# A change to a kernel

A Trainium2 kernel in Tile. Each change is traced through the code before it is run; then its result is given, and at the end why.

## The inputs

From the reference program:

~~~python
D_MODEL = 1024
BATCH = 1
SEQ = 1024
DEPTH = 2
DEC_BATCH = 1
DEC_SEQ = 32
PAST_LEN = 128
CHUNK = 64
N_A = DEPTH // 2
N_B = DEPTH - N_A
D_MIX = D_MODEL
CONV_W = 3
N_HEADS = 16
HEAD_DIM = D_MODEL // N_HEADS
D_ATT = N_HEADS * HEAD_DIM
D_FF = 2816
Q_BLOCK = 128
EPS = 1e-6
kernel_name = "yoco_shortconv_fox_convffn_step"
_drawn_inputs = setup_inputs
def setup_inputs(seed: int = 0) -> dict:
    key = jax.random.key(seed)
    ks = jax.random.split(key, 24)
    f32 = jnp.float32
    nrm = lambda k, shape, s: jax.random.normal(k, shape, f32) * s
    gain = lambda k, shape: 1.0 + 0.01 * jax.random.normal(k, shape, f32)
    w_kv = nrm(ks[9], (D_MODEL, 2 * D_ATT + N_HEADS), D_MODEL ** -0.5)
    w_kv = w_kv.at[:, 2 * D_ATT:].multiply(0.1)
    return {
        "x_prompt": nrm(ks[0], (BATCH, SEQ, D_MODEL), 1.0),
        "x_sample": nrm(ks[1], (DEC_BATCH, DEC_SEQ, D_MODEL), 1.0),
        "state_conv_a": nrm(ks[2], (N_A, DEC_BATCH, CONV_W - 1, D_MIX), 1.0),
        "state_ffn_conv": nrm(ks[3], (DEPTH, DEC_BATCH, CONV_W - 1, 2 * D_FF), 1.0),
        "cache_k": nrm(ks[4], (DEC_BATCH, PAST_LEN, N_HEADS, HEAD_DIM), 1.0),
        "cache_v": nrm(ks[5], (DEC_BATCH, PAST_LEN, N_HEADS, HEAD_DIM), 1.0),
        "cache_logf": jax.nn.log_sigmoid(4.0 + 0.1 * jax.random.normal(ks[6], (DEC_BATCH, PAST_LEN, N_HEADS), f32)),
        "a_norm": gain(ks[7], (N_A, D_MODEL)),
        "w_a_in": nrm(ks[8], (N_A, D_MODEL, 3 * D_MIX), D_MODEL ** -0.5),
        "a_conv_w": nrm(ks[10], (N_A, CONV_W, D_MIX), CONV_W ** -0.5),
        "w_a_out": nrm(ks[11], (N_A, D_MIX, D_MODEL), D_MIX ** -0.5),
        "kv_norm": gain(ks[12], (D_MODEL,)),
        "w_kv": w_kv,
        "b_f": 4.0 + 0.1 * jax.random.normal(ks[13], (N_HEADS,), f32),
        "b_norm": gain(ks[14], (N_B, D_MODEL)),
        "w_q": nrm(ks[15], (N_B, D_MODEL, D_ATT), D_MODEL ** -0.5),
        "w_o": nrm(ks[16], (N_B, D_ATT, D_MODEL), D_ATT ** -0.5),
        "ffn_norm": gain(ks[17], (DEPTH, D_MODEL)),
        "w_ffn_up": nrm(ks[18], (DEPTH, D_MODEL, 2 * D_FF), D_MODEL ** -0.5),
        "ffn_conv_w": nrm(ks[19], (DEPTH, CONV_W, 2 * D_FF), CONV_W ** -0.5),
        "w_ffn_down": nrm(ks[20], (DEPTH, D_FF, D_MODEL), D_FF ** -0.5),
        "final_norm": gain(ks[21], (D_MODEL,)),
    }
def setup_inputs(seed=0):
    import zlib
    import numpy as np
    out = dict(_drawn_inputs(seed))
    spreads = {}
    factors = {'cache_logf': 200.0,
     'a_norm': 3.829,
     'kv_norm': 157.76,
     'b_norm': 200.0,
     'ffn_norm': 26.765,
     'final_norm': 163.425,
     'cache_k': 29.063,
     'cache_v': 37.474}
    for name, (base, spread) in spreads.items():
        noise = np.random.default_rng([zlib.crc32(name.encode()), seed]).standard_normal(out[name].shape)
        drawn = base * np.exp(spread * noise) if base else spread * noise
        out[name] = __import__('jax').numpy.asarray(drawn.astype(out[name].dtype))
    for name, factor in factors.items():
        out[name] = (out[name] * factor).astype(out[name].dtype)
    return out
~~~

## The kernel

This version passes the check below. Parts that the changes do not touch are left out, as marked.

~~~python
from contextlib import ExitStack, contextmanager
from itertools import zip_longest
import numpy as np
import concourse.bass as bass
import concourse.bacc as bacc
import concourse.tile as tile
from concourse import mybir
from concourse.bass_utils import run_bass_kernel_spmd
from concourse.masks import make_identity
F32 = mybir.dt.float32
BF = mybir.dt.bfloat16
F32R = mybir.dt.float32r
AF = mybir.ActivationFunctionType
OP = mybir.AluOpType
D = 1024
SEQ = 1024
DEC = 32
PAST = 128
HEADS = 16
HD = 64
DFF = 2816
EPS = 1e-6
TT = SEQ + DEC
S0 = SEQ
# ... lines 25 to 31 stand in the diff
NF = DFF // 128
NP = HEADS // 2
# ... lines 34 to 43 stand in the diff
        return [(slice(*c), slice(*c))]
    return [(slice(a, b), slice(a + i * before - less, b + i * before - less)) for a, b, i in cut if a < b]
class Net:
    def __init__(self, ctx, tc, a):
        self.tc, self.nc, self.a = tc, tc.nc, a
        self.xp = ctx.enter_context(tc.tile_pool(name="xp", bufs=3 * NK))
        self.np_ = ctx.enter_context(tc.tile_pool(name="np", bufs=1))
        self.wp = ctx.enter_context(tc.tile_pool(name="wp", bufs=2))
        self.cp = ctx.enter_context(tc.tile_pool(name="cp", bufs=1))
        self.sm = ctx.enter_context(tc.tile_pool(name="sm", bufs=2))
        self.ps = ctx.enter_context(tc.tile_pool(name="ps", bufs=1, space=bass.MemoryType.PSUM))
        self.dr = ctx.enter_context(tc.tile_pool(name="dr", bufs=1, space=bass.MemoryType.DRAM))
        self.wide = True
        self.turn = 0
        self.xd = self.dr.tile([NK, 128, TT], F32, name="xd")
        self.last = []
        self.ready = []
    def keep(self, name, shape=None, dt=F32):
        return self.xp.tile(shape or [128, TT], dt, name=name, tag="x")
    def slot(self, name, shape=None, dt=F32, tag="slot", bufs=None):
        return self.ph.tile(shape or [128, TT], dt, name=name, tag=tag, **({"bufs": bufs} if bufs else {}))
    def temp(self, name):
        return self.slot(name, None, F32, *self.temps)
    @contextmanager
    def phase(self, bufs, temps=("slot", None)):
        self.temps = temps
# ... lines 70 to 76 stand in the diff
        tag = WIDE[self.turn % len(WIDE)]
        self.turn += 1
        return self.bank(tag)
    def const(self, name, src, shape):
        t = self.cp.tile(shape, F32, name=name)
        self.nc.sync.dma_start(t, src)
        return t
# ... lines 84 to 89 stand in the diff
        nc.vector.memset(self.ones, 1.0)
        self.epst = self.cp.tile([128, 1], F32, name="epst")
# ... lines 92 to 103 stand in the diff
            nc.scalar.activation(h[:, i:j], raw[:, i:j], AF.Copy)
            nc.vector.tensor_sub(l[:, i:j], raw[:, i:j], h[:, i:j].bitcast(F32))
        return h, l
    def split(self, src, name, gain=None, keep=True, cuts=((slice(0, TT), slice(0, TT)),)):
        nc = self.nc
        h, l = ((self.keep if keep else self.slot)(name + i, dt=F32R) for i in "hl")
        for d, p in cuts:
            if gain is None:
                self.high = nc.scalar.activation(h[:, d], src[:, p], AF.Copy)
                nc.vector.tensor_sub(l[:, d], src[:, p], h[:, d].bitcast(F32))
            else:
                self.high = nc.scalar.activation(h[:, d], src[:, p], AF.Copy, scale=gain)
                nc.vector.scalar_tensor_tensor(l[:, d], src[:, p], gain, h[:, d].bitcast(F32),
                                               op0=OP.mult, op1=OP.subtract)
        return h, l
    def chain(self, ps, w, xs, c, ks=None):
        nc = self.nc
        n = len(xs)
        for i in ks or range(n):
            (xh, xl), (wh, wl) = xs[i], w[i]
            nc.tensor.matmul(ps, wh, xh[:, c[0]:c[1]], start=(i == 0), stop=False)
            nc.tensor.matmul(ps, wh, xl[:, c[0]:c[1]], start=False, stop=False)
            nc.tensor.matmul(ps, wl, xh[:, c[0]:c[1]], start=False, stop=(i == n - 1))
# ... lines 127 to 134 stand in the diff
        return ps
    def unit(self, src, xs, dst, before=0):
        nc = self.nc
        h, l = self.ready.pop(0) if self.ready else self.weights(src)
        w = [(h[:, k], l[:, k]) for k in range(NK)]
        if self.fresh:
            for t, c in zip(self.outer(w, xs, CH), CH):
                for p, d in spread(c, before):
                    nc.scalar.activation(dst[:, d], t[:, p.start - c[0]:p.stop - c[0]], AF.Copy)
            self.raws.append((dst, before))
            self.fresh -= 1
            if not self.fresh:
                self.settle()
            return
        for c in CH:
            ps = self.dbank()[:, :c[1] - c[0]]
            self.chain(ps, w, xs, c)
            for p, d in spread(c, before):
                nc.vector.tensor_mul(dst[:, d], ps[:, p.start - c[0]:p.stop - c[0]], self.rs[:, p])
    def settle(self):
        for r, c in self.rstd(self.acc):
            for t, before in self.raws:
                for p, d in spread(c, before):
                    self.nc.vector.tensor_mul(t[:, d], t[:, d], r[:, p.start - c[0]:p.stop - c[0]])
# ... lines 159 to 167 left out
    def rstd(self, acc, cuts=CH):
# ... lines 169 to 171 left out
        for c in cuts:
            cs = slice(*c)
            ps = self.dbank()[:, :c[1] - c[0]]
            nc.tensor.matmul(ps, self.ones, acc[:, cs], start=True, stop=True)
            nc.scalar.activation(e[:, cs], ps, AF.Sqrt, bias=self.epst, scale=1.0 / D)
            nc.vector.tensor_scalar(w[:, cs], ps, -0.5 / D, -0.5 * EPS, op0=OP.mult, op1=OP.add)
            nc.vector.reciprocal(out[:, cs], e[:, cs])
            nc.vector.tensor_mul(e[:, cs], out[:, cs], out[:, cs])
            nc.vector.tensor_mul(e[:, cs], e[:, cs], w[:, cs])
            nc.vector.scalar_tensor_tensor(out[:, cs], e[:, cs], 1.5, out[:, cs], op0=OP.add, op1=OP.mult)
            yield out[:, cs], c
    def finish(self, units, acts, x):
        nc, g = self.nc, len(acts)
        ws = [self.weights(u, keep=True) for u in units]
        acc = self.np_.tile([128, TT], F32, name="acc")
        norm = self.rstd(acc, ENDS)
        for c in ENDS:
            cs, n = slice(*c), c[1] - c[0]
# ... lines 190 to 196 stand in the diff
            r, _ = next(norm)
            per = 2
            for m in range(0, NK, per):
                y = self.keep("y", [128, per, n])
                for i in range(per):
                    gain = self.gain[:, 5, m + i:m + i + 1]
                    if c is ENDS[-1] and m + per < NK:
                        nc.vector.scalar_tensor_tensor(y[:, i], x[m + i][:, cs], gain, r, op0=OP.mult, op1=OP.mult)
                    else:
                        nc.scalar.activation(y[:, i], x[m + i][:, cs], AF.Copy, scale=gain)
                        nc.gpsimd.tensor_mul(y[:, i], y[:, i], r)
                nc.sync.dma_start(self.a["o_y"][m:m + per, :, cs].rearrange("m p c -> p m c"), y)
    def halo(self, u, st):
        v = bass.AP(tensor=u.tensor, offset=u.offset, ap=[u.ap[0], [SEQ + PAD, 2], [1, PAD]])
        self.nc.gpsimd.tensor_copy(v, st.rearrange("p (a b) -> p a b", b=2))
    def tail(self, dst, u):
        v = bass.AP(tensor=u.tensor, offset=u.offset + SEQ, ap=[u.ap[0], [PAD + DEC, 2], [1, PAD]])
# ... lines 214 to 221 left out
    def down(self, units, acts, x, done=None):
        for _ in self.down_steps(units, acts, x, done):
            pass
    def down_steps(self, units, acts, x, done=None):
# ... lines 226 to 242 left out
    def normed(self, x, name, gain, first=False):
        acc = self.np_.tile([128, TT], F32, name="acc")
        parts = {}
        def f(m):
            parts[m] = self.split(x[m], name, None if gain is None else self.gain[:, gain, m:m + 1],
                                  cuts=[(slice(*c),) * 2 for c in (CH if first and m == 0 else ((0, TT),))])
# ... lines 249 to 251 left out
    def pipeline(self, n, group, make, down, done):
        acts, pend = [], None
        first = n % group
        groups = [list(range(first))] if first else []
        groups += [list(range(i, i + group)) for i in range(first, n, group)]
        for gi, g in enumerate(groups):
            mine = []
            for j, i in enumerate(g):
                mine.append(make(i))
                if j == 0 and pend and not (gi == len(groups) - 1):
                    down(*pend, None)
                    pend = None
            if pend:
                down(*pend, None)
            pend = (gi, mine)
        down(*pend, done)
    def convs(self, state, taps, n):
        t = self.slot("cv", [128, 11, n])
        st, cw, out = (t[:, i:j].rearrange("p i n -> p (i n)").rearrange("p (n i) -> p n i", n=n)
# ... lines 271 to 274 left out
    def mixer(self, x, parts, done):
        a, nc = self.a, self.nc
        xs = [parts[k] for k in range(NK)]
        st, cw, out = self.convs(a["st_a"], a["cw_a"], NK)
# ... lines 279 to 297 left out
    def ffn(self, l, x, parts, done):
        a, nc = self.a, self.nc
        xs = [parts[k] for k in range(NK)]
        st, cw, out = self.convs(a["st_f"][l], a["cw_f"][l], 2 * NF)
# ... lines 302 to 309 left out
        def make(t):
            g = up(t)
            v = up(NF + t) if self.fresh else None
# ... lines 313 to 316 left out
            return self.split(v, "act", keep=False, cuts=spread((0, TT), PAD, PAD))
        def down(gi, acts, done):
            u = gi * 4 - 2 if gi else 0
            (self.down if done or gi < NF // 4 else self.finish)(a["w_down"][l, u:u + len(acts)], acts, x,
                                                                 *([done] if done else []))
        self.pipeline(NF, 4, make, down, done)
        nc.sync.dma_start(a["o_conv_f"][l], out)
    def masks(self):
# ... lines 325 to 333 stand in the diff
        raw = self.keep("wfr", [128, NK, H])
        nc.sync.dma_start(raw, a["w_f"])
        nc.vector.tensor_mul(raw, raw, self.gain[:, 2, :, None].to_broadcast([128, NK, H]))
        w = self.keep("wf", [128, NK, 48], F32R)
        nc.vector.memset(w.bitcast(F32), 0.0)
        nc.scalar.activation(w[:, :, 0:H], raw, AF.Copy)
# ... lines 340 to 346 stand in the diff
        z = self.keep("z", [H, TT])
        low = self.keep("zl", [H, TT])
        for t in CH:
            n = t[1] - t[0]
            ps = self.bank("s")
            for k, (xh, xl) in enumerate(xs):
                nc.tensor.matmul(ps[:48, :n], w[:, k], xh[:, t[0]:t[1]], start=(k == 0), stop=False)
                nc.tensor.matmul(ps[:48, :n], w[:, k], xl[:, t[0]:t[1]], start=False, stop=(k == NK - 1))
            nc.scalar.activation(low[:, t[0]:t[1]], ps[32:32 + H, :n], AF.Copy)
            nc.vector.tensor_add(z[:, t[0]:t[1]], ps[:H, :n], low[:, t[0]:t[1]])
            nc.vector.tensor_mul(z[:, t[0]:t[1]], z[:, t[0]:t[1]], self.rs[:H, t[0]:t[1]])
        yield
        ps = self.bank("s")[:, :nb * H].rearrange("p (b h) -> p b h", h=H)
        for b in range(NK + 1):
            n = min(128, TT - b * 128)
            nc.tensor.transpose(ps[:n, b], z[:, b * 128:b * 128 + n], self.ident[:H, :H])
        for rows, bs in ((128, slice(0, NK)), (ls, slice(NK, NK + 1))):
# ... lines 364 to 385 left out
        for _ in range(3):
# ... lines 387 to 389 left out
        nc.tensor.matmul(loc, tri, run, start=True, stop=True)
# ... lines 391 to 407 left out
        yield
        yield
        for src, dst, old in ((ek, self.kb, self.cb), (eq, self.qb, None)):
            t = self.keep("er", [4 * H, TT])
            for b0 in range(0, NK + 1, 4):
                ps = self.bank("s")
                n = min(512, TT - b0 * 128)
                for b in range(b0, min(NK + 1, b0 + 4)):
                    m = min(128, TT - b * 128)
                    nc.tensor.transpose(ps[:4 * H, (b - b0) * 128:(b - b0) * 128 + m],
                                        src[:m, b].rearrange("p h r -> p (h r)"), self.ident[:m, :m])
                if b0 + 4 > NK and old is not None:
                    nc.tensor.transpose(ps[:4 * H, 128:256], src[:, NK + 1].rearrange("p h r -> p (h r)"), self.ident)
                    told = self.keep("er2", [4 * H, PAST])
# ... lines 422 to 434 stand in the diff
        lo = dst.rearrange("p b (x c) -> p b x c", c=64)[:, :, 1:3]
# ... lines 436 to 546 stand in the diff
    def mix(self, s, j, probs, direct=None):
        nc = self.nc
        half = ORDER.index(j) % 2
# ... lines 550 to 566 stand in the diff
                    if kt > 2 * j + q:
                        continue
                    nc.tensor.transpose(ps[:, n:n + 128], probs[q][:, kt * 128:(kt + 1) * 128], self.ident)
                    n += 128
            pt = self.slot("pt", [128, 1024], F32R, "pt", 3)
            nc.scalar.activation(pt[:, :n], ps[:, :n], AF.Copy)
            nc.vector.tensor_sub(pt[:, 512:512 + n], ps[:, :n], pt[:, :n].bitcast(F32))
# ... lines 574 to 582 stand in the diff
        t = self.slot("ot", [128, 512], F32, "ot", 2)
        m = n * len(starts)
        nc.scalar.activation(t[own, :m], ob[other, :m], AF.Copy)
        nc.vector.tensor_add(t[own, :m], ob[own, :m], t[own, :m])
        if direct:
            for k, c in enumerate(starts):
                ks = slice(k * n, (k + 1) * n)
                oh, ol = (d[own, c:c + n] for d in direct)
                nc.scalar.activation(oh, t[own, ks], AF.Copy)
                nc.vector.tensor_sub(ol, t[own, ks], oh.bitcast(F32))
            return
        hi = self.slot("oh", [128, 512], F32R, "oh", 1)
        nc.scalar.activation(hi[own, :m], t[own, :m], AF.Copy)
        nc.vector.tensor_sub(t[own, :m], t[own, :m], hi[own, :m].bitcast(F32))
        for k, c in enumerate(starts):
            ks = slice(k * n, (k + 1) * n)
            nc.sync.dma_start(self.oh[h // 2][own, c:c + n], hi[own, ks].bitcast(F32))
            nc.sync.dma_start(self.ol[h // 2][own, c:c + n], t[own, ks])
# ... lines 601 to 607 stand in the diff
            qa, qb = t["qa"][:, q], t["qb"][:68, q]
            for dst, ka, kb in ((ps[:DEC, :PAST], s["ca"][:, i], s["cb"][:68, i]),
# ... lines 610 to 618 stand in the diff
        pt = self.slot("spt", [128, 2, 128], F32R, "pt", 3)
        for r, c in ((128, 0), (DEC, 2 * DEC)):
            cs = slice(c, c + 2 * DEC)
            nc.scalar.activation(pt[:r, 0, cs], ps[:r, cs], AF.Copy)
            nc.vector.tensor_sub(pt[:r, 1, cs], ps[:r, cs], pt[:r, 0, cs].bitcast(F32))
        ob = self.bank("o")
# ... lines 625 to 631 stand in the diff
                    n += 1
# ... lines 633 to 658 stand in the diff
        for t, src in zip(acts, (self.oh, self.ol)):
            t = t.bitcast(F32)
            if starts is None:
                nc.sync.dma_start(t, src[p])
                continue
            nc.sync.dma_start(t[0:64], src[p][0:64])
# ... lines 665 to 715 stand in the diff
            else:
                with self.tc.issue_after(self.last[-3].ins):
                    acts = [self.gather(p) for p in ps]
            if first == 0:
                for m in range(NK):
                    x[m] = self.keep(f"x{m}")
# ... lines 722 to 738 stand in the diff
def build(ctx, tc, a):
    net = Net(ctx, tc, a)
    nc = net.nc
    net.consts()
    x = [net.keep(f"x{m}") for m in range(NK)]
    for m in range(NK):
        for c in CH if m == 0 else ((0, TT),):
            nc.sync.dma_start(x[m][:, c[0]:c[1]], a["x"][m][:, c[0]:c[1]])
            if m == 0 and c == CH[0]:
                net.ready.append(net.weights(a["w_in"][NK], cuts=((0, 2), (2, 8))))
        if m == 1:
            net.ready.append(net.weights(a["w_in"][2 * NK]))
# ... lines 751 to 777 left out
def up_units(w):
    w = np.asarray(w)
    m = w.shape[1] // 128
    return np.ascontiguousarray(w.reshape(w.shape[0] // 128, 128, m, 128).transpose(2, 1, 0, 3)).reshape(m, 128, -1)
# ... lines 782 to 791 left out
def state(s):
    s = cols(s)
    return np.ascontiguousarray(np.concatenate([np.zeros_like(s), s], axis=1).transpose(0, 2, 1))
def lay(i):
    i = {k: np.asarray(v) for k, v in i.items()}
    x = np.concatenate([i["x_prompt"][0].T, i["x_sample"][0].T], axis=1)
    wkv, wq = i["w_kv"], i["w_q"][0]
    gains = np.stack([i["a_norm"][0], i["ffn_norm"][0], i["kv_norm"], i["b_norm"][0], i["ffn_norm"][1], i["final_norm"]])
    return {
        "x": np.ascontiguousarray(x).reshape(NK, 128, TT),
        "gains": cols(gains),
        "w_in": up_units(i["w_a_in"][0]),
        "w_out": down_units(i["w_a_out"][0]),
        "st_a": state(i["state_conv_a"][0, 0]),
        "cw_a": np.ascontiguousarray(cols(i["a_conv_w"][0]).transpose(0, 2, 1)),
        "w_up": np.stack([up_units(w) for w in i["w_ffn_up"]]),
# ... lines 808 to 817 stand in the diff
        "c_f": np.ascontiguousarray(i["cache_logf"][0]),
    }
OUTS = {
    "o_y": (NK, 128, TT), "o_k": (NP, 128, TT), "o_v": (NP, 128, TT), "o_f": (SEQ + DEC, HEADS),
    "o_conv_a": (128, NK, 4), "o_conv_f": (2, 128, 2 * NF, 4),
}
def kernel(**inputs):
# ... lines 825 to 827 left out
    for n, v in ins.items():
        arrays[f"in_{n}"] = v
        args[n] = nc.dram_tensor(f"in_{n}", v.shape, mybir.dt.from_np(v.dtype), kind="ExternalInput").ap()
    for n, shape in OUTS.items():
        args[n] = nc.dram_tensor(f"out_{n}", shape, F32, kind="ExternalOutput").ap()
# ... lines 833 to 836 left out
def unlay(o):
# ... lines 838 to 842 left out
    kp, ks = tokens(o["o_k"])
    vp, vs = tokens(o["o_v"])
    fp, fs = c(o["o_f"][:SEQ]), c(o["o_f"][SEQ:])
    ca = o["o_conv_a"].transpose(2, 1, 0).reshape(4, D)
# ... lines 847 to 852 left out
~~~

## The check

Each version is built for the chip and then run in the instruction-level simulator with its race detector on. The run must end, and the outputs must be finite and agree with the reference within bounds. A version can fail by a data race, a semaphore race, a deadlock, NaN or inf, wrong values, a read of memory that it has not written, or a refusal by the build. The simulator fills memory that was never written with NaN and refuses most reads of bytes that still belong to an earlier tile. Tile gives a tile its slot at its first write; tiles of one tag take their slots in the order in which the code first writes them, while other ready work may be reordered; a deadlock over slots is found when the kernel is built.

## Change 1, to the kernel above

~~~diff
--- before.py
+++ after.py
@@ -25,7 +25,8 @@
 PAD = 2
 TC = TT + PAD
 CA = ((0, 384), (384, 768), (768, TT))
-HALF = ((slice(0, 64), slice(64, 128)), (slice(64, 128), slice(0, 64)))
+LO, HI = slice(0, 64), slice(64, 128)
+HALF = ((LO, HI), (HI, LO))
 CH = ((0, 352), (352, 704), (704, TT))
 ENDS = tuple((i, i + TT // 4) for i in range(0, TT, TT // 4))
 NK = D // 128
@@ -34,10 +35,10 @@
 SLOTS = 17
 NEG = -3.0e38
 ORDER = (0, 2, 1, 3)
-BANKS = dict(d=2, s=2, t=3, o=1)
-WIDE = ''.join(t * n for t, n in BANKS.items())
+BANKS = dict(d=(3, 512), s=(2, 1024), o=(1, 512))
+WIDE = ''.join(t * n for t, (n, _) in BANKS.items())
 AHEAD = 30
-LEAD = 11
+MATMULS = 6
 def spread(c, before, less=0):
     cut = [(max(c[0], a), min(c[1], b), i) for i, (a, b) in enumerate(((0, SEQ), (SEQ, TT)), 1)]
     if not before:
@@ -70,7 +71,8 @@
         with self.tc.tile_pool(name="ph", bufs=bufs) as self.ph:
             yield
     def bank(self, tag):
-        return self.ps.tile([128, 512], F32, name="pb_" + tag, tag=tag, bufs=BANKS[tag])
+        n, w = BANKS[tag]
+        return self.ps.tile([128, w], F32, name="pb_" + tag, tag=tag, bufs=n)
     def dbank(self):
         if not self.wide:
             return self.bank("d")
@@ -84,6 +86,9 @@
     def consts(self):
         nc, a = self.nc, self.a
         self.gain = self.const("gain", a["gains"], [128, 6, NK])
+        self.kq = self.cp.tile([128, 2, NK], F32, name="kq")
+        nc.vector.tensor_copy(self.kq[:, 0], self.gain[:, 2])
+        nc.vector.tensor_scalar(self.kq[:, 1], self.gain[:, 3], HD ** -0.5, None, op0=OP.mult)
         self.ident = self.cp.tile([128, 128], F32, name="ident")
         make_identity(nc, self.ident)
         self.ones = self.cp.tile([128, 128], F32, name="ones")
@@ -92,12 +97,15 @@
         nc.vector.memset(self.epst, EPS)
     def weights(self, src, gain=None, keep=False, cuts=((0, 8),)):
         nc = self.nc
-        raw = self.wp.tile([128, NK, 128], F32, name="wraw")
+        raw = self.wp.tile([128, NK, 128], F32, name="wraw", bufs=1)
         src = src.rearrange("p (k c) -> p k c", c=128)
         for i, j in cuts:
             nc.sync.dma_start(raw[:, i:j], src[:, i:j])
         if gain is not None:
-            nc.gpsimd.tensor_mul(raw, raw, self.gain[:, gain, :, None].to_broadcast([128, NK, 128]))
+            n = 128 // len(gain)
+            for i, g in enumerate(gain):
+                cs = slice(i * n, (i + 1) * n)
+                nc.gpsimd.tensor_mul(raw[:, :, cs], raw[:, :, cs], g[:, :, None].to_broadcast([128, NK, n]))
         h, l = (self.keep(n, [128, NK, 128], F32R) if keep else self.wp.tile([128, NK, 128], F32R, name=n)
                 for n in ("wh", "wl"))
         for i, j in cuts:
@@ -127,8 +135,7 @@
     def start(self, acc, fresh):
         self.acc, self.fresh, self.raws, self.rs = acc, fresh, [], None
     def outer(self, w, xs, cuts):
-        ps = [(self.dbank() if self.wide or len(cuts) < 3 else self.bank(t))[:, :c[1] - c[0]]
-              for c, t in zip(cuts, "ddt")]
+        ps = [self.dbank()[:, :c[1] - c[0]] for c in cuts]
         for k in range(NK):
             for t, c in zip(ps, cuts):
                 self.chain(t, w, xs, c, range(k, k + 1))
@@ -190,7 +197,7 @@
             self.turn = WIDE.index("o")
             for m in range(NK):
                 w = [tuple(t[:, i % 8] for t in ws[i // 8]) for i in range(m * g, m * g + g)]
-                ps = self.bank("dst"[m % 3])[:, :n]
+                ps = self.bank("ds"[m % 2])[:, :n]
                 self.chain(ps, w, acts, c)
                 nc.vector.tensor_add(x[m][:, cs], x[m][:, cs], ps)
                 self.square_add(x[m][:, cs], acc[:, cs], m, True)
@@ -325,9 +332,9 @@
         nc = self.nc
         jp = self.keep("jp", [128, 128], mybir.dt.int32)
         nc.gpsimd.iota(jp, pattern=[[1, 128]], base=0, channel_multiplier=-1)
-        self.mask = self.slot("mask", [128, 512], BF, "mask", 1)
+        self.mask = self.slot("mask", [128, SEQ], BF, "mask", 1)
         nc.vector.memset(self.mask, 0.0)
-        nc.vector.tensor_scalar(self.mask[:, 384:], jp, 0.0, NEG, op0=OP.is_gt, op1=OP.mult)
+        nc.vector.tensor_scalar(self.mask[:, SEQ - 128:], jp, 0.0, NEG, op0=OP.is_gt, op1=OP.mult)
     def forget(self, xs):
         nc, a = self.nc, self.a
         H, nb, ls = HEADS, NK + 2, TT - SEQ
@@ -340,7 +347,7 @@
         nc.vector.tensor_sub(w[:, :, 32:32 + H], raw, w[:, :, 0:H].bitcast(F32))
         bf = self.const("bf", a["b_f"], [128, H])
         tri = self.keep("tri", [128, 128])
-        nc.vector.tensor_scalar(tri, self.mask[:, 384:], 0.0, None, op0=OP.is_lt)
+        nc.vector.tensor_scalar(tri, self.mask[:, SEQ - 128:], 0.0, None, op0=OP.is_lt)
         nc.vector.tensor_add(tri, tri, self.ident)
         f, u, v, d, e, lf, base, c = (self.keep("f" + n, [128, nb, H]) for n in "zuvdelbc")
         nc.vector.memset(f, 0.0)
@@ -422,13 +429,12 @@
                     nc.scalar.activation(told, ps[:4 * H, 128:256], AF.Copy)
                     nc.sync.dma_start(old, told)
                 nc.scalar.activation(t[:, b0 * 128:b0 * 128 + n], ps[:4 * H, :n], AF.Copy)
-            nc.sync.dma_start(dst[:, 64:68], t)
+            nc.sync.dma_start(dst, t)
     def scratch(self):
-        self.kd, self.kb, self.qa, self.qb, self.vd, self.vs, self.cb, self.oh, self.ol = (
+        self.kb, self.qb, self.cb, self.oh, self.ol = (
             self.dr.tile(shape, F32, name=n) for n, shape in (
-                ("kd", [NP, 128, TT]), ("kbd", [HEADS, 68, TT]), ("qad", [HEADS, 128, TT]),
-                ("qbd", [HEADS, 68, TT]), ("vd", [HEADS, 128, NK, 128]), ("vsd", [NP, DEC, 256]),
-                ("cbd", [HEADS, 4, PAST]), ("ohd", [NP, 128, TT]), ("old", [NP, 128, TT])))
+                ("kbd", [HEADS, 4, TT]), ("qbd", [HEADS, 4, TT]), ("cbd", [HEADS, 4, PAST]),
+                ("ohd", [NP, 128, TT]), ("old", [NP, 128, TT])))
     def put(self, dst, src):
         nc = self.nc
         hi = dst.rearrange("p b (x c) -> p b x c", c=64)[:, :, 0:4:3]
@@ -436,111 +442,78 @@
         v = src.rearrange("p b (x c) -> p b x c", c=64)
         nc.scalar.activation(hi, v, AF.Copy)
         nc.vector.tensor_sub(lo, v, hi.bitcast(F32))
-    def halves(self, t, n):
-        nc = self.nc
-        h = self.slot("sh", [128, 384], F32R, "sh", 1)
-        l = self.slot("sl", [128, 384], F32R, "sl", 1)
-        nc.scalar.activation(h[:, :n], t, AF.Copy)
-        nc.vector.tensor_sub(l[:, :n], t, h[:, :n].bitcast(F32))
-        return h[:, :n].bitcast(F32), l[:, :n].bitcast(F32)
-    def keys(self, p, k, c):
-        nc, cs, hs = self.nc, slice(*c), slice(2 * p, 2 * p + 2)
-        nc.sync.dma_start(self.a["o_k"][p][:, cs], k)
-        h, l = self.halves(k, c[1] - c[0])
-        nc.sync.dma_start(self.kd[p][:, cs], h)
-        nc.sync.dma_start(self.kb[hs, 0:64, cs], l)
-    def queries(self, p, q, c):
-        nc, cs, hs = self.nc, slice(*c), slice(2 * p, 2 * p + 2)
-        h, l = self.halves(q, c[1] - c[0])
-        nc.sync.dma_start(self.qa[hs, 0:64, cs], h)
-        nc.sync.dma_start(self.qa[hs, 64:128, cs], l)
-        self.last.append(nc.sync.dma_start(self.qb[hs, 0:64, cs], h))
-    def values(self, p, v, c):
+    def stacks(self, h):
+        def new(name):
+            return self.slot(name, None, F32R, "stk", 4) if h % 3 == 2 else self.keep(name, dt=F32R)
+        return {"h": h, **{n: new(n) for n in ("ka", "kb", "qa", "qb")}}
+    def fill(self, s, t, c):
+        nc, cs, h = self.nc, slice(*c), s["h"]
+        self.last.append(nc.sync.dma_start(self.a["o_k"][h // 2][HALF[h % 2][0], cs], t[LO]))
+        nc.scalar.activation(s["ka"][LO, cs], t[LO], AF.Copy)
+        nc.scalar.activation(s["qa"][HI, cs], t[HI], AF.Copy)
+        nc.vector.tensor_sub(s["ka"][HI, cs], t[LO], s["ka"][LO, cs].bitcast(F32))
+        nc.vector.tensor_sub(s["qa"][LO, cs], t[HI], s["qa"][HI, cs].bitcast(F32))
+        nc.scalar.activation(s["kb"][LO, cs], t[LO], AF.Copy)
+        nc.scalar.activation(s["qb"][LO, cs], t[HI], AF.Copy)
+    def rows(self, s):
+        for n, src in (("kb", self.kb), ("qb", self.qb)):
+            self.nc.sync.dma_start(s[n][64:68].bitcast(F32), src[s["h"]])
+    def values(self, p, vp, v, c):
         nc = self.nc
         cs = slice(*c)
         nc.sync.dma_start(self.a["o_v"][p][:, cs], v)
-        ps = self.bank("t")
+        ps = self.bank("d")
         b0, b1 = c[0] // 128, min(SEQ, c[1]) // 128
         n = b1 - b0
         for b in range(n):
             nc.tensor.transpose(ps[:, b * 128:(b + 1) * 128], v[:, b * 128:(b + 1) * 128], self.ident)
-        t = self.slot("vst", [128, 3, 256], F32R, "vst", 1)
         if c[1] == TT:
             o = S0 - c[0]
             nc.tensor.transpose(ps[:DEC, 384:], v[:, o:o + DEC], self.ident)
-            self.put(t[:DEC, n:n + 1], ps[:DEC, 384:][:, None])
-            nc.sync.dma_start(self.vs[p], t[:DEC, n].bitcast(F32))
-        self.put(t[:, :n], ps[:, :n * 128].rearrange("p (b c) -> p b c", c=128))
-        for i in range(2):
-            nc.sync.dma_start(self.vd[2 * p + i][:, b0:b1], t[:, :n, i * 128:(i + 1) * 128].bitcast(F32))
+            self.put(vp[:DEC, NK:], ps[:DEC, 384:][:, None])
+        self.put(vp[:, b0:b1], ps[:, :n * 128].rearrange("p (b c) -> p b c", c=128))
     def cached(self, p):
         nc, a = self.nc, self.a
-        cache = self.slot("cache", [128, 4, 2, PAST], F32R, "cache", 1)
-        raw = self.slot("craw", [128, 2, PAST], F32, "stage", 2)
-        nc.sync.dma_start(raw[:, 0], a["c_k"][p])
-        nc.sync.dma_start(raw[:, 1], a["c_v"][p])
+        cache = self.slot("cache", [128, 3, 2, PAST], F32R, "cache", 1)
+        raw = self.slot("craw", [128, 3, PAST], F32, "stage", 3)
+        nc.sync.dma_start(raw[LO, 0:2], a["c_k"][p].rearrange("(i d) c -> d i c", d=64))
+        nc.sync.dma_start(raw[:, 2], a["c_v"][p])
         ca, cb = cache[:, 0], cache[:, 1]
-        for i, (own, other) in enumerate(HALF):
-            nc.scalar.activation(ca[own, i], raw[own, 0], AF.Copy)
-            nc.vector.tensor_sub(cb[0:64, i], raw[own, 0], ca[own, i].bitcast(F32))
-            nc.sync.dma_start(ca[other, i].bitcast(F32), ca[own, i].bitcast(F32))
-            nc.sync.dma_start(cb[64:68, i].bitcast(F32), self.cb[2 * p + i])
+        nc.scalar.activation(ca[LO], raw[LO, 0:2], AF.Copy)
+        nc.vector.tensor_sub(ca[HI], raw[LO, 0:2], ca[LO].bitcast(F32))
+        nc.scalar.activation(cb[LO], raw[LO, 0:2], AF.Copy)
+        nc.sync.dma_start(cb[64:68].bitcast(F32), self.cb[2 * p:2 * p + 2].rearrange("i r c -> r i c"))
         vc = cache[:, 2:3].rearrange("p b h c -> p b (h c)")
-        vs = cache[:DEC, 3:4].rearrange("p b h c -> p b (h c)")
-        self.put(vc, raw[:, 1:2])
-        nc.sync.dma_start(vs[:, 0].bitcast(F32), self.vs[p])
-        return {"ca": ca, "cb": cb, "vc": vc, "vs": vs}
-    def load(self, h):
-        nc = self.nc
-        p, own = h // 2, HALF[h % 2][0]
-        def new(name):
-            return self.slot(name, None, F32R, "stk", 4) if h % 3 == 2 else self.keep(name, dt=F32R)
-        s = {n: new(n) for n in ("ka", "kb", "qa", "qb")}
-        s["vt"] = self.slot("vt", [128, NK, 128], F32R, "vt", 2)
-        f = {n: t.bitcast(F32) for n, t in s.items()}
-        s["h"] = h
-        nc.sync.dma_start(f["qa"], self.qa[h])
-        nc.sync.dma_start(f["qb"][:68], self.qb[h])
-        nc.sync.dma_start(f["ka"], self.kd[p][own][None].to_broadcast([2, 64, TT]))
-        nc.sync.dma_start(f["kb"][:68], self.kb[h])
-        nc.sync.dma_start(f["vt"], self.vd[h])
-        return s
+        self.put(vc, raw[:, 2:3])
+        return {"ca": ca, "cb": cb, "vc": vc}
     def soften(self, blocks, rows):
         nc = self.nc
         nb = len(blocks)
-        st = self.sm.tile([128, 8], F32, name="st", bufs=6)
-        for i, (banks, m, prob) in enumerate(blocks):
-            at = 0
-            for j, (ps, w) in enumerate(banks):
-                nc.vector.tensor_tensor_reduce(prob[:, at:at + w], ps[:rows, :w],
-                                               self.mask[:rows, 384 + m - w:384 + m] if j == len(banks) - 1
-                                               else self.mask[:rows, 0:1].to_broadcast([rows, w]),
-                                               -1.0, -NEG, OP.add, OP.min, st[:rows, 2 * j + i:2 * j + i + 1])
-                at += w
-        if len(blocks[-1][0]) == 2:
-            nc.vector.tensor_tensor(st[:rows, 0:nb], st[:rows, 0:nb], st[:rows, 2:2 + nb], op=OP.min)
-        for i, (banks, m, prob) in enumerate(blocks):
+        st = self.sm.tile([128, 6], F32, name="st", bufs=6)
+        for i, (ps, m, prob) in enumerate(blocks):
+            w, end = ps.shape[-1], SEQ - 128 + m
+            nc.vector.tensor_tensor_reduce(prob, ps, self.mask[:rows, end - w:end], -1.0, -NEG, OP.add, OP.min,
+                                           st[:rows, i:i + 1])
+        for i, (ps, m, prob) in enumerate(blocks):
             nc.scalar.activation(prob, prob, AF.Exp, bias=st[:rows, i:i + 1], scale=-1.0,
-                                 accum_out=st[:rows, 4 + i:5 + i])
-        nc.vector.reciprocal(st[:rows, 6:6 + nb], st[:rows, 4:4 + nb])
-        for i, (banks, m, prob) in enumerate(blocks):
-            nc.vector.tensor_scalar(prob, prob, st[:rows, 6 + i:7 + i], None, op0=OP.mult)
+                                 accum_out=st[:rows, 2 + i:3 + i])
+        nc.vector.reciprocal(st[:rows, 4:4 + nb], st[:rows, 2:2 + nb])
+        for i, (ps, m, prob) in enumerate(blocks):
+            nc.vector.tensor_scalar(prob, prob, st[:rows, 4 + i:5 + i], None, op0=OP.mult)
     def scores(self, s, j):
         nc = self.nc
         blocks = []
         for b in (2 * j, 2 * j + 1):
             q = slice(b * 128, (b + 1) * 128)
             n = (b + 1) * 128
-            banks = []
+            ps = self.bank("s")
             for k0 in range(0, n, 512):
                 ks = slice(k0, min(n, k0 + 512))
-                ps, w = self.bank("s"), min(n, k0 + 512) - k0
-                nc.tensor.matmul(ps[:, :w], s["qa"][:, q], s["ka"][:, ks], start=True, stop=False)
-                nc.tensor.matmul(ps[:, :w], s["qb"][:68, q], s["kb"][:68, ks], start=False, stop=True)
-                banks.append((ps, w))
+                nc.tensor.matmul(ps[:, ks], s["qa"][:, q], s["ka"][:, ks], start=True, stop=False)
+                nc.tensor.matmul(ps[:, ks], s["qb"][:68, q], s["kb"][:68, ks], start=False, stop=True)
             if j > 1 or b == 2 * j:
                 slot, at = self.slot("prob", [128, SEQ], F32, "prob", 4), 0
-            blocks.append((banks, 128, slot[:, at:at + n]))
+            blocks.append((ps[:, :n], 128, slot[:, at:at + n]))
             at += n
         self.soften(blocks, 128)
         return [b[2] for b in blocks]
@@ -550,17 +523,19 @@
         if half == 0:
             s["ob"] = self.bank("o")
         ob = s["ob"][:, half * 256:half * 256 + 256]
+        i = s["h"] % 2
+        vt = s["v"][:, :NK, i * 128:(i + 1) * 128]
         pend = []
         def av(b, pt, n):
             for kt in (2 * b, 2 * b + 1):
                 off = (kt - 2 * b) * 256
                 m = min(256, n - off)
                 for h in range(2):
-                    nc.tensor.matmul(ob[:, 256 - m:], s["vt"][:, kt], pt[:, h * 512 + off:h * 512 + off + m],
+                    nc.tensor.matmul(ob[:, 256 - m:], vt[:, kt], pt[:, h * 512 + off:h * 512 + off + m],
                                      start=(kt == 0 and h == 0), stop=(kt == 2 * j + 1 and h == 1),
                                      skip_group_check=True)
         for b in range(j + 1):
-            ps = self.bank("t")
+            ps = self.bank("d")
             n = 0
             for kt in (2 * b, 2 * b + 1):
                 for q in (0, 1):
@@ -574,9 +549,11 @@
             pend.append((b, pt, n))
             if len(pend) > 1:
                 av(*pend.pop(0))
+                yield 0.9
         av(*pend.pop(0))
         if half:
             self.join(s["h"], s["ob"], [b * 256 for b in ORDER[ORDER.index(j) - 1:ORDER.index(j) + 1]], 256, direct)
+        yield 0.9
     def join(self, h, ob, starts, n, direct=None):
         nc = self.nc
         own, other = HALF[h % 2]
@@ -601,7 +578,7 @@
     def sample(self, heads, s):
         nc = self.nc
         q = slice(S0, TT)
-        prob = self.slot("sprob", [128, 2, PAST + DEC], F32, "sprob", 1)
+        prob = self.slot("sprob", [128, 2, PAST + DEC], F32, "stage", 3)
         blocks = []
         for i, t in enumerate(heads):
             ps = self.bank("s")
@@ -610,9 +587,9 @@
                                 (ps[:DEC, PAST:PAST + DEC], t["ka"][:, q], t["kb"][:68, q])):
                 nc.tensor.matmul(dst, qa, ka, start=True, stop=False)
                 nc.tensor.matmul(dst, qb, kb, start=False, stop=True)
-            blocks.append(([(ps, PAST + DEC)], DEC, prob[:DEC, i]))
+            blocks.append((ps[:DEC, :PAST + DEC], DEC, prob[:DEC, i]))
         self.soften(blocks, DEC)
-        ps = self.bank("t")
+        ps = self.bank("d")
         for i in range(2):
             nc.tensor.transpose(ps[:, i * DEC:(i + 1) * DEC], prob[:DEC, i, :PAST], self.ident[:DEC, :DEC])
             nc.tensor.transpose(ps[:DEC, (2 + i) * DEC:(3 + i) * DEC], prob[:DEC, i, PAST:], self.ident[:DEC, :DEC])
@@ -625,7 +602,7 @@
         for i in range(2):
             dst = ob[:, i * DEC:(i + 1) * DEC]
             n = 0
-            for r, v, c in ((128, s["vc"], 0), (DEC, s["vs"], 2)):
+            for r, v, c in ((128, s["vc"], 0), (DEC, heads[0]["v"][:DEC, NK:], 2)):
                 for h in range(2):
                     nc.tensor.matmul(dst, v[:r, 0, i * 128:(i + 1) * 128], pt[:r, h, (c + i) * DEC:(c + i + 1) * DEC],
                                      start=(n == 0), stop=(n == 3), skip_group_check=True)
@@ -633,26 +610,24 @@
         for i in range(2):
             self.join(heads[i]["h"], ob[:, i * DEC:(i + 1) * DEC], [S0], DEC)
     def attend(self):
-        pend, heads = None, [self.load(0)]
+        pend = None
         for h in range(HEADS):
-            s = heads[h]
+            s = self.heads[h]
             if h % 2 == 0:
                 pair = self.cached(h // 2)
             for j in ORDER:
-                if j == ORDER[2] and h + 1 < HEADS:
-                    heads.append(self.load(h + 1))
                 pr = self.scores(s, j)
-                yield 0.107 * (4 * j + 3)
+                yield h, 0.107 * (4 * j + 3)
                 if pend:
-                    self.mix(*pend)
-                    yield 0.107 * (8 * pend[1] + 7)
+                    for cost in self.mix(*pend):
+                        yield h, cost
                 pend = (s, j, pr)
                 if h % 2 and j == ORDER[0]:
-                    self.sample(heads[h - 1:h + 1], pair)
-                    yield 2.0
+                    self.sample(self.heads[h - 1:h + 1], pair)
+                    yield h, 1.0
         self.acts = [self.gather(NP - 2), self.gather(NP - 1, [b * 256 for b in ORDER[:2]])]
-        self.mix(*pend, self.acts[-1])
-        yield 0.107 * (8 * pend[1] + 7)
+        for cost in self.mix(*pend, self.acts[-1]):
+            yield HEADS - 1, cost
     def gather(self, p, starts=None):
         nc = self.nc
         acts = [self.keep("act", dt=F32R) for _ in "hl"]
@@ -665,51 +640,63 @@
             for cs in [slice(c, c + 256) for c in starts] + [slice(SEQ, TT)]:
                 nc.sync.dma_start(t[64:128, cs], src[p][64:128, cs])
         return acts
-    def weave(self, main, total, other, steps, lead):
-        at, n = 0.0, 0
+    def weave(self, main, total, fillers):
+        head, at, n = None, 0.0, 0
         while True:
             with self.tc.high_priority(offset=AHEAD):
-                cost = next(main, None)
-            if cost is None:
-                break
-            while n < steps and n * total < (at + lead) * steps:
+                h, cost = next(main, (None, 0.0))
+            if h != head:
+                if head is not None:
+                    for _ in other:
+                        pass
+                if h is None:
+                    return
+                head, at, n = h, 0.0, 0
+                steps, other = fillers(h)
+            at += cost
+            while n < steps and n * total < at * steps:
                 n += 1
                 next(other, None)
-            at += cost
-        for _ in other:
-            pass
     def attention(self, x, parts, done):
         nc, a = self.nc, self.a
         xs = [parts[k] for k in range(NK)]
         self.scratch()
         self.masks()
         self.wide = False
+        self.heads, self.vs = [], {}
         forget = self.forget(xs)
-        def dense(p):
-            for src, scale, put, g in ((a["w_kv"][NP + p], 1.0, self.values, 2),
-                                       (a["w_kv"][p], 1.0, self.keys, 2),
-                                       (a["w_q"][p], HD ** -0.5, self.queries, 3)):
-                h, l = self.weights(src, g)
-                w = [(h[:, t], l[:, t]) for t in range(NK)]
-                if self.fresh:
-                    raw = self.temp("raw")
-                    for t, c in zip(self.outer(w, xs, CA), CA):
-                        nc.scalar.activation(raw[:, c[0]:c[1]], t, AF.Copy)
-                    self.raws.append((raw, 0))
-                    self.fresh = 0
-                    self.settle()
-                    for c in CA:
-                        put(p, raw[:, c[0]:c[1]], c)
-                    yield
-                    continue
-                for cs in (CA[:1], CA[1:]) if p == NP - 1 and put == self.queries else zip(CA):
-                    for d, c in zip(self.outer(w, xs, cs), cs):
-                        n = c[1] - c[0]
-                        t = self.slot("stage", [128, 384], F32, "stage", 2)
-                        nc.vector.scalar_tensor_tensor(t[:, :n], d, scale, self.rs[:, c[0]:c[1]],
-                                                       op0=OP.mult, op1=OP.mult)
-                        put(p, t[:, :n], c)
+        def dense(src, gain, put):
+            h, l = self.weights(src, gain)
+            w = [(h[:, t], l[:, t]) for t in range(NK)]
+            if self.fresh:
+                raw = self.temp("raw")
+                for t, c in zip(self.outer(w, xs, CA), CA):
+                    nc.scalar.activation(raw[:, c[0]:c[1]], t, AF.Copy)
+                self.raws.append((raw, 0))
+                self.fresh = 0
+                self.settle()
+                for c in CA:
+                    put(raw[:, c[0]:c[1]], c)
+                yield
+                return
+            for c in CA:
+                d, n = self.dbank()[:, :c[1] - c[0]], c[1] - c[0]
+                for k in range(NK):
+                    self.chain(d, w, xs, c, range(k, k + 1))
+                    if k % 2 and k + 1 < NK:
                         yield
+                t = self.slot("stage", [128, 384], F32, "stage", 3)
+                nc.vector.tensor_mul(t[:, :n], d, self.rs[:, c[0]:c[1]])
+                put(t[:, :n], c)
+                yield
+        def keys(h):
+            s = self.stacks(h)
+            self.heads.append(s)
+            s["v"] = self.vs[h // 2]
+            yield from dense(a["w_kq"][h], (self.kq[:, 0], self.kq[:, 1]), lambda t, c: self.fill(s, t, c))
+        def values(p):
+            vp = self.vs[p] = self.slot("vp", [128, NK + 1, 256], F32R, "vp", 2)
+            yield from dense(a["w_v"][p], (self.gain[:, 2],), lambda t, c: self.values(p, vp, t, c))
         def outs(ps, first, done=None):
             if done:
                 acts = self.acts
@@ -722,17 +709,34 @@
                     with self.tc.issue_after(self.last[-1].ins):
                         nc.sync.dma_start(x[m], self.xd[m])
             yield from self.down_steps(a["w_o"][first:first + len(ps)], acts, x, done)
-        def filler():
-            for p in range(1, NP):
-                yield from dense(p)
-            for every, ps, first in ((2, range(0, 4), 0), (4, range(4, 6), 4)):
-                for i, _ in enumerate(outs(ps, first)):
-                    if i % every == every - 1:
-                        yield
-        for _ in zip_longest(dense(0), forget):
+        def mixed(h, vals):
+            other = keys(h)
+            for i, _ in enumerate(other):
+                yield
+                if i % 2 and vals:
+                    next(vals, None)
+                    yield
+            self.rows(self.heads[h])
+        half = {}
+        def fillers(h):
+            if h == HEADS - 1:
+                def last():
+                    yield from outs(range(0, 4), 0)
+                    yield from outs(range(4, 6), 4)
+                return 6 * NK, last()
+            p = h // 2 + 1
+            if p < NP and h % 2 == 0:
+                half[p] = values(p)
+                next(half[p], None)
+            v = half.get(p)
+            return 18 if v else 12, mixed(h + 1, v)
+        def first():
+            yield from values(0)
+            yield from keys(0)
+        for _ in zip_longest(first(), forget):
             pass
-        self.wide = False
-        self.weave(self.attend(), 208.0, filler(), 9 * (NP - 1) + 3 * NK // 2 + 3 * NK // 4, LEAD)
+        self.rows(self.heads[0])
+        self.weave(self.attend(), 13.0, fillers)
         self.wide = True
         for _ in outs(range(6, 8), 6, done):
             pass
@@ -808,10 +812,10 @@
         "w_down": np.stack([down_units(w, (2, 4, 4, 4, 4, 4)) for w in i["w_ffn_down"]]),
         "st_f": np.stack([state(s) for s in i["state_ffn_conv"][:, 0]]),
         "cw_f": np.stack([np.ascontiguousarray(cols(w).transpose(0, 2, 1)) for w in i["ffn_conv_w"]]),
-        "w_kv": up_units(wkv[:, :2 * D]),
+        "w_v": up_units(wkv[:, D:2 * D]),
+        "w_kq": up_units(np.stack([wkv[:, :D].reshape(D, HEADS, HD), wq.reshape(D, HEADS, HD)], axis=2).reshape(D, 2 * D)),
         "w_f": np.ascontiguousarray(wkv[:, 2 * D:].reshape(NK, 128, HEADS).transpose(1, 0, 2)),
         "b_f": np.ascontiguousarray(np.broadcast_to(i["b_f"], (128, HEADS))),
-        "w_q": up_units(wq),
         "w_o": down_units(i["w_o"][0], (4, 2, 2)),
         "c_k": np.ascontiguousarray(i["cache_k"][0].transpose(1, 2, 0)).reshape(NP, 128, PAST),
         "c_v": np.ascontiguousarray(i["cache_v"][0].reshape(PAST, NP, 128).transpose(1, 0, 2)),
~~~

### Trace

1. Hunks in diff order.
 - `HALF` is respelt with `LO`, `HI`. `BANKS` becomes d 3×512, s 2×1024, o 1×512 fp32 columns; tag "t" goes.
 - `bank` takes a width. `consts` adds `kq`. `weights` has `wraw` at bufs=1 and takes tuples of gains. `outer` always uses `dbank`; `finish` uses "ds".
 - The mask widens to `SEQ` columns. DRAM `kb`/`qb` shrink to 4 rows per head.
 - `keys`/`queries`/`load` become `stacks`/`fill`/`rows`; `fill` writes its part of the stacks from compute engines, `rows` its rows by DMA. `values` writes tile `vp` directly (bufs 2). `cached` loses `vs`.
 - `soften`/`scores` use one two-bank tile. `mix` becomes a generator on "d". `sample`'s prob moves to tag "stage".
 - `attend`, `weave` and `fillers` pace work per head. `lay` packs `w_v` and `w_kq`.

2. PSUM. d: 3 tiles × 2048 B = 3 banks; s: 2 × 4096 B = 4 banks; o: 1. The sum is 8, the count the Trainium skill gives for PSUM. Each score matmul writes `ps[:, ks]` with `ks` at most 512 wide starting at 0 or 512, so it stays within one bank. `WIDE` is "dddsso", so `WIDE.index("o")` is 5 and exists.

3. Space. Per partition: mask +1024, `sh`/`sl` −3072, `vst` −3072, `vt` −8192, `vp` +18432, stage +1536, `sprob` −1280, cache −1024, `wraw` −4096, `kq` +64. The net is +320 B. One of the `np` tiles and the phase arguments are not printed, so no total can be formed.

4. Gains. `kq` is [128, 2, 8]; in `weights`, n = 64 for two gains, and `g[:, :, None]` broadcasts to [128, 8, 64] over `raw[:, :, cs]`. `w_kq` stacks K and Q per head, so columns 0:64 are k of the head and 64:128 its q. The factor `HD ** -0.5` moves into `kq[:, 1]`, so `dense` needs only `rs`. Values agree.

5. `fill` arithmetic. `ka` = [kh; kl], `qa` = [ql; qh], `kb[LO]` = kh, `qb[LO]` = qh. The two products give ql·kh + qh·kl + qh·kh plus the four forget rows: the three-term product as before. Are the two SBUF inputs of each `tensor_sub` in one quadrant? `t[LO]` with `ka[LO]` start at 0, `t[HI]` with `qa[HI]` start at 64, so the Trainium skill's hazard about VectorE inputs starting in different quadrants does not arise.

6. `vp`. For c=(768,1056), blocks 6 and 7 go to `vp[:, 6:8]` and the 32 sample tokens to `vp[:DEC, NK:]`; `sample` reads only `[:DEC, NK:]`. `put` orders columns hi0, lo0, lo1, hi1, so `vt` at `i * 128` has the layout `join` expects. Those bytes are written before being read, provided the filler is complete by then.

7. Stacks in slots. Heads h−1, h, h+1 are alive at once until the pair is sampled. Exactly one of three consecutive heads has h % 3 == 2 and uses "stk" (4); the other two take 8 "x" slots beside the 16 of `xs`. That is 24 of 24, which fits. Whether forget's own tiles overlap head 0's depends on yields in unprinted lines.

8. "d" in the weave. The keys chain and the values chain may each hold one tile across yields; `mix`, `sample` or a `values` transpose takes the third, and each releases it without waiting for the held chains' future work. No cycle shows.

9. Pacing, then. Who writes `kb[64:68]` and `qb[64:68]`? Only `rows`. For head 0 it is called after `zip_longest(first(), forget)` and before `weave`: written in time. For later heads it is the last line of `mixed`, after the loop: `self.rows(self.heads[h])`.

10. Count `mixed`. `dense` yields four times per cut (k=1, 3, 5 and after `put`), so 12 times per key set. With `vals` there are 6 more yields: 18 in all, and 12 without. `fillers` returns `18 if v else 12` as `steps`, and the pacing loop stops at `n < steps`. Even a complete 18 calls leave the generator standing on its 18th yield; `rows` runs only on call 19. So pacing never emits it; only the drain `for _ in other: pass` can.

11. When does the drain run? `h, cost = next(main, (None, 0.0))` comes first, and `if h != head` is tested afterwards. On a head change, `next(main)` resumes `attend` past the previous head's last yield, enters the next turn, and executes `pr = self.scores(s, j)` before reaching `yield h, ...`. So the new head's first scores are traced before the drain.

12. First trip by hand. At head 0 there is no pending mix at the start. Scores cost 0.107 × (3+11+7+15) = 3.852; the mixes of j = 0, 2, 1 yield 1+3+2 times 0.9 = 5.4. `at` ends at 9.252. The loop runs while n × 13 < 9.252 × 18, so n < 12.81 and n ends at 13. Thirteen calls are 9 key steps and 4 value steps. Keys fill c0 at step 4 and c1 at step 8; c2 and `rows` are outstanding.

13. Then `next(main)` enters head 1 with `s = self.heads[1]`, j = 0, tracing for b=0:
 `nc.tensor.matmul(ps[:, ks], s["qb"][:68, q], s["kb"][:68, ks], start=False, stop=True)`.
 Partitions 0:64, columns 0:128 were written by `fill` of c0. Partitions 64:68 have no write in the code so far. Does anything else cover them? `fill` writes `kb[LO]` and `qb[LO]` only; `stacks` has no memset; the removed `load` used to bring all 68 rows by DMA before use. Nothing closes it.

14. Can Tile order the DMA first? Its dependencies come from access history in trace order, so the later `rows` DMA is a write after a read and must wait for that matmul. Scheduling cannot turn it round, and `high_priority` only moves the scores earlier.

15. A middle trip. At an even head such as 4, `at` is 3.852 + 9.0 = 12.852; n < 17.8 gives 18 calls, so all fills are emitted but not `rows`. At an odd head (13.852) the cap of 18 binds, with the same result. At head 14, `steps` is 12 and `rows` for head 15 waits for call 13. Every head from 1 to 15 has the fault.

16. The end. At h=15 the two `outs` give 6 × NK = 48 steps, and the final drain follows the end of `main`. `self.last[-3]` now names head 15's first `o_k` DMA, traced by then. x slots: 8 acts + 8 x + 4 stacks + 4 in `self.acts` = 24. This part fits.

17. Weighing. The earliest certain fault is head 1's first score matmul reading `qb[64:68]` and `kb[64:68]`, which are not yet written and whose slot bytes are fresh or an earlier tile's. It holds on every schedule. NaN or wrong scores would be only its consequence. An unseen slot deadlock at build is possible but has no printed support. The forecast is a refused read of unwritten or stale bytes.

Verdict before the run: it reads memory that it has not written, or goes out of bounds (chance of passing: 4 in 100).

### Result

The version read memory that it had not written, or went out of bounds.

~~~text
RuntimeError: Attempt to read data for sbuf tensor qb_9983 (id: 626) accessed memory that's potentially conflicting with
  - ekt_9824 (line 63, 
~~~

## Trying a fix

Steps 9 to 13 found it. The message's `qb_9983` is the stack whose rows 64:68 `rows` fills too late; the "potentially conflicting" `ekt_9824` is likely a `forget` tile whose slot it took. The message is cut after "line 63,". `weave` must drain before a new head's `scores`.

~~~diff
--- before.py
+++ after.py
@@ -613,4 +613,5 @@
         pend = None
         for h in range(HEADS):
+            yield h, 0.0
             s = self.heads[h]
             if h % 2 == 0:
~~~

The zero-cost yield shows `weave` the new head before `cached` or `scores` is traced, so the drain reaches `rows` and both DMAs precede the first read. Since 0 is added to `at`, the number of paced calls stays the same, and no tile is added. The remaining risk is the changed trace order around the slots of "d", "stage" and "x", or a later fault that the refused read hid; neither has printed support. Chance of passing: 83 in 100.

The patched version passed the check.

The run confirms that the added `yield h, 0.0` removes the refused read and that the changed trace order makes no slot deadlock; the patched version was not run on a chip. The patch cures the fault. It gives up tracing a new head's first scores ahead of the old head's leftover filler steps, which they do not all need. That `ekt` is a `forget` tile remains a guess at left-out lines.

## Why change 1 failed

The code decides: bytes of a tile must be written in program order before a score matmul reads them. Tile orders by traced accesses, so a DMA traced later becomes a write after that read. Before the change, `load` brought all 68 rows by DMA before `scores`.

A chip would be harmed: by the code, an earlier tile's data would enter the score product in place of the forget rows (not run).

The trace in hindsight. The forecast was right, by the real cause. Steps 9 to 14 decided it, and recounting agrees with them.

Step 3's "The net is +320 B" omits `st`, cut from 8 to 6 fp32 columns in six buffers: counted raw that is 48 B less, or +272 B. If each tile is padded to 32 B per partition, `st` still takes 32 B a buffer and the figure stands.

Step 7 left head 0's overlap with forget's tiles to unprinted lines, and step 3 could form no total. The patched version passes with the same tiles, so slots and space suffice; step 8's finding of no cycle also stands. Step 17 left "fresh or an earlier tile's" open: the message says earlier. Its possible deadlock at build did not occur.

To carry over. When a load before use is replaced by writes from a paced generator, check for each read that the writes of the bytes it reads are emitted before it, including the reads that the consumer emits before its first yield under the new key. Writes of bytes that a read does not touch may be emitted after it.
